# A change to a kernel

A Trainium2 kernel in raw Bass. Each change is traced through the code before it is run; then its result is given, and at the end why.

## The inputs

From the reference program:

~~~python
D_MODEL = 2048
BATCH = 1
SEQ = 256
DEPTH = 1
GRID_W = 64
D_ATTN = D_MODEL // 2
HEAD_DIM = 128
N_ATTN_HEADS = D_ATTN // HEAD_DIM
WIN_R = 8
WIN_C = 16
D_REC = D_MODEL - D_ATTN
REC_BLOCKS = 8
REC_BLOCK_W = D_REC // REC_BLOCKS
CONV_W = 4
C_RG = 8.0
D_IN_PROJ = 3 * D_ATTN + 2 * D_REC
D_FF = -(-8 * D_MODEL // (3 * 256)) * 256
D_PLE = 256
EPS = 1e-6
NEG_INF = -1e9
GLA_HEADS = 4
GLA_DK = 64
GLA_DV = 128
GLA_GATE_RANK = 16
GLA_TAU = 16.0
GLA_CHUNK = 64
DIL_HEADS = 12
DIL_PATTERNS = ((128, 1), (512, 4), (2048, 16))
ROPE_THETA = 500000.0
ROPE_DIM = HEAD_DIM // 4
MASK_VALUE = -1e30
PEER_HEADS = 8
PEER_NKEYS = 128
PEER_NEXPERTS = PEER_NKEYS * PEER_NKEYS
PEER_QDIM = 256
PEER_TOPK = 16
PEER_TOKEN_BLOCK = 128
GLA_QK_W = GLA_HEADS * GLA_DK
GLA_V_W = GLA_HEADS * GLA_DV
DIL_W = DIL_HEADS * HEAD_DIM
MIX_W = GLA_V_W + DIL_W
IN_SPLITS = (GLA_QK_W, GLA_QK_W, GLA_V_W, GLA_GATE_RANK, GLA_GATE_RANK, GLA_V_W, DIL_W, DIL_W, DIL_W)
IN_W = sum(IN_SPLITS)
def setup_inputs(seed=0):
    out = dict(first_inputs(seed))
    for name, value in second_inputs(seed + 1).items():
        if name != "x":
            out[name + "_2"] = value
    return out
def setup_inputs(seed=0):
    import zlib
    import numpy as np
    out = dict(_drawn_inputs(seed))
    spreads = {}
    factors = {'rpb': 4.123,
     'b_rg_a': 8.0,
     'b_rg_i': 8.0,
     'g_attn_out': 3.862,
     'g_rec_out': 3.746,
     'g_mix_post': 2.938,
     'g_ffn_pre': 3.043,
     'g_ffn_post': 3.99,
     'g_ple_pre': 7.586,
     'g_ple_post': 4.067,
     'norm1_g_2': 5.567,
     'gla_up_f_2': 3.262,
     'gla_bias_f_2': 6.991,
     'gla_up_b_2': 3.577,
     'gla_bias_b_2': 7.076,
     'gla_out_g_2': 25.692,
     'q_norm_g_2': 8.0,
     'k_norm_g_2': 8.0,
     'norm2_g_2': 33.68}
    for name, (base, spread) in spreads.items():
        noise = np.random.default_rng([zlib.crc32(name.encode()), seed]).standard_normal(out[name].shape)
        drawn = base * np.exp(spread * noise) if base else spread * noise
        out[name] = jnp.asarray(drawn.astype(out[name].dtype))
    for name, factor in factors.items():
        out[name] = (out[name] * factor).astype(out[name].dtype)
    return out
~~~

## The kernel

This version passes the check below. Parts that the changes do not touch are left out, as marked.

~~~python
import numpy as np
import concourse.bass as bass
from concourse import mybir
from contextlib import ExitStack
F32 = mybir.dt.float32
F32R = mybir.dt.float32r
U32 = mybir.dt.uint32
BF16 = mybir.dt.bfloat16
ALU = mybir.AluOpType
ACT = mybir.ActivationFunctionType
AX = mybir.AxisListType
P = 128
T = 256
# ... lines 14 to 19 left out
NCH = 512
HD = 128
SCALE = HD ** -0.5
HEADS1 = 8
HEADS2 = 12
# ... lines 25 to 27 left out
PIECE = 1024
STAGES = [("in1", 80), ("out1", 32), ("ffn", 176), ("down", 88), ("gate", 32), ("in2", 96),
          ("out2", 32), ("query", 32), ("peer_down", 256), ("peer_up", 256)]
ROUND0, _n = {}, 0
for _name, _pieces in STAGES:
    ROUND0[_name] = _n // 4
# ... lines 34 to 36 left out
def after(name, pieces):
    return 4 * ROUND0[name] + pieces
# ... lines 39 to 51 left out
def shape_constants():
# ... lines 53 to 69 left out
    col = np.arange(64)
# ... lines 71 to 75 left out
    times = (gap <= 64).astype(np.float32) + (gap % 4 == 0) + (gap % 16 == 0)
    times = times.reshape(TT, P, T).transpose(1, 0, 2).astype(np.float32)
    dil = np.stack([np.where(times == 0, -1e30, 0.0), times], 1).astype(np.float32)
    return c, band, dil
def build(nc, stream, cols, cons, band, dil, x, rpb, w_gates, gains, p_t, w_proj, w_gd, up_fb,
          qk_gain, sub_keys, spill, out):
    ctx = ExitStack()
    with ctx:
# ... lines 84 to 87 left out
        def place(name, shape, at, dt=F32):
            return nc.alloc_sbuf_tensor_at(name, shape, dt, offset=base + at)
# ... lines 90 to 102 left out
        W_AT = RING_AT + 40960
        assert base + W_AT + 131072 <= nc.sbuf_usable_end, (base, nc.sbuf_usable_end)
        xx = place("xx", [P, KB, 2, T], X_AT, F32R)
        xh, xl = xx[:, :, 0, :], xx[:, :, 1, :]
# ... lines 107 to 111 left out
        Z_AT = W_AT + 40960
# ... lines 113 to 115 left out
        def col(name, i, n=1):
            o, _ = COLS[name]
            return cols_sb[:, o + i:o + i + n]
# ... lines 119 to 121 left out
        ps = ctx.enter_context(nc.psum_tensor("ps", [P, 8, 512], F32))
        loaded = [sem(f"loaded{k}") for k in range(4)]
        hi_done, unit_used, half_used = sem("hi_done"), sem("unit_used"), sem("half_used")
        lo_done = [sem(f"lo_done{k}") for k in range(4)]
        free_d, free_a = sem("free_d"), sem("free_a")
        x_hi, x_lo = sem("x_hi"), sem("x_lo")
# ... lines 128 to 138 left out
        at_s, at_b, at_m, at_e, at_p, at_t, at_c, at_o, at_f = (sem(n) for n in (
# ... lines 140 to 149 left out
        g_pe, g_dve, g_act = sem("gla_pe"), sem("gla_dve"), sem("gla_act")
        qk_reduced, qk_ms, qk_rt, qk_ready, qk_turned, q_copied, k_copied = (
            sem(n) for n in ("qk_reduced", "qk_ms", "qk_rt", "qk_ready",
                             "qk_turned", "q_copied", "k_copied"))
        got_dil, got_keys = sem("got_dil"), sem("got_keys")
# ... lines 155 to 198 left out
        CSP = 104
# ... lines 200 to 206 left out
        qn, kn, vn = (place(n, [P, TT, HEADS2 * HD], Z_AT + 12288 * k)
                      for k, n in enumerate(("qn", "kn", "vn")))
        qk_n = (qn, kn)
        GZ = Z_AT + 36864
        qa_t = place("qa_t", [P, 2, T], GZ)
        ka_t = place("ka_t", [P, 2, T], GZ + 2048)
        va = place("va", [P, TT, GLA_W], GZ + 4096)
        sra = place("sra", [P, TT, GLA_W], GZ + 8192)
        g1, g2, g3, g4 = (place(f"g{k + 1}", [P, 4, T], GZ + 12288 + 4096 * k) for k in range(4))
        kst = place("kst", [P, TT, 4, P], GZ + 12288)
        sc_t = place("sc_t", [P, 4, 512], GZ + 28672)
        state = place("state", [P, 2, 3, 2, P], GZ + 36864)
        o_n = place("o_n", [P, TT, GLA_W], GZ + 43008)
        sqt = place("sqt", [P, TT, NCH], GZ + 47104)
        rope_t = place("rope_t", [P, 4, 12, 16], GZ + 47104)
        qkg = place("qkg", [P, 2, HD], GZ + 51200)
        wgd = place("wgd", [P, KB, 32], GZ + 28672)
        wgd_h = place("wgd_h", [P, KB, 32], GZ + 28672 + 2048, F32R)
        wgd_l = place("wgd_l", [P, KB, 32], GZ + 28672 + 4096, F32R)
        gd_t = place("gd_t", [32, T], GZ + 28672 + 6400)
        up = place("up", [32, 512], GZ + 28672 + 7424)
        q_t2 = place("q_t2", [P, HEADS2, T], W_AT + 16384)
# ... lines 229 to 234 stand in the diff
        sc_rest = place("sc_rest", [P, 32, NKEY], W2_AT + 24576)
        cand = place("cand", [P, 16, 256], W2_AT)
        cand_rest = place("cand_rest", [P, 16, 256], W2_AT + 24576)
        pick = place("pick", [P, 256, 16], W2_AT + 24576)
        R_AT = W2_AT + 40960
        top = place("top", [P, 32, 16], R_AT)
# ... lines 241 to 295 left out
        def tr_slot(s):
            return ps[:, 4 + s % 4, (s // 4) * T:(s // 4) * T + T]
        @block.sync
        def _(sp):
# ... lines 300 to 308 left out
            for b in range(8):
                sp.wait_ge(fin_done, b + 1)
                tt, c = out_part(b)
                sp.dma_start(out[tt * P:(tt + 1) * P, c * NCH:(c + 1) * NCH],
                             hx_end[:, tt, c * NCH:(c + 1) * NCH]).then_inc(out_stored, 16)
# ... lines 314 to 331 left out
        def _(act):
# ... lines 333 to 336 left out
            def take_hi(i, k, first=False):
                if isinstance(i, int) and (i, k) in ahead:
                    return
                act.wait_ge(loaded[k], i * 16 + 16)
                if not first:
                    act.wait_ge(unit_used, i * 4 + (k - 3))
                nc.scalar.activation(hi[:, k, :], raw[:, k, :], ACT.Copy).then_inc(hi_done, 1)
            def take_ahead(i, *ks):
                for k in ks:
                    take_hi(i, k)
                    ahead.add((i, k))
            def norm(n, gain, following=None):
# ... lines 349 to 365 left out
                for kb in range(KB):
                    act.wait_ge(tr_done, 16 * n + kb + 1)
                    nc.scalar.activation(xh[:, kb, :], tr_slot(kb % 8), ACT.Copy,
                                         scale=col(gain, kb)).then_inc(x_hi, 1)
# ... lines 370 to 372 left out
            nc.scalar.activation(st(LAMW, 16), st(LAMW, 16), ACT.Exp, scale=-1.0).then_inc(soft_e, 1)
# ... lines 374 to 379 left out
            def tanh_group(g, n):
                z, which = g // 2, g % 2
# ... lines 382 to 386 left out
                nc.scalar.activation(to, ps[:, 4 + n // 2, (n % 2) * T:(n % 2) * T + T], ACT.Tanh,
                                     scale=0.5, bias=st(BA2 + 16 * which + 8 * z + n))\
                    .then_inc(tanh_done, 1)
            def decay(z, n):
# ... lines 391 to 398 left out
                nc.scalar.activation(th_a[:, z, n, :], th_a[:, z, n, :], ACT.Exp,
                                     scale=st(CSP + 16 + c), bias=st(CSP + 16 + c))\
# ... lines 401 to 405 left out
            def gelu(b):
                act.wait_ge(unit_used, after("in1", 18 + 2 * b))
                nc.scalar.activation(yg[:, b, :], t_bank(b % 4), ACT.Gelu_apprx_tanh)\
                    .then_inc(free_a, 1)
# ... lines 410 to 412 left out
            def attend(n0, heads, slots, times):
                s_sb, p_sb_, pt = slots
                def exps(h):
                    n = n0 + h
                    act.wait_ge(at_m, n + 1)
                    for qt in range(TT):
                        if times is None:
# ... lines 420 to 428 left out
                def copy_turned(h):
                    n = n0 + h
                    act.wait_ge(at_t, n + 1)
                    if h >= 2:
                        act.wait_ge(at_o, n - 1)
# ... lines 434 to 443 stand in the diff
                nc.scalar.activation(mo_r[:, branch, :], mo_r[:, branch, :], ACT.Sqrt)\
                    .then_inc(mo_rt, 1)
            def mo_split(branch):
                act.wait_ge(mo_ready, 1 + branch)
                src, kb0 = ((xc, 8), (attn_t, 0))[branch]
                for n in range(8):
                    nc.scalar.activation(xh[:, kb0 + n, :], src[:, n, :], ACT.Copy,
                                         scale=col("g_mo", kb0 + n)).then_inc(x_hi, 1)
            exps, copy_turned = attend(0, HEADS1, at1, None)
# ... lines 453 to 467 left out
            for h in range(HEADS1 - 2):
                task(57 + 4 * h, exps, h)
                task(59 + 4 * h, copy_turned, h)
            for u in range(4, 80):
                take_hi(u // 4, u % 4)
# ... lines 473 to 481 left out
            act.wait_ge(unit_used, after("in1", 80))
# ... lines 483 to 486 left out
            act.wait_ge(x_lo, 32)
            act.dma_start(gbc[:], gains[0]).then_inc(got_gain, 16)
            def post_squares(name):
                per = 22 if name == "down" else 8
                a0 = {"out1": 8, "down": 56}[name]
                def squares(where):
                    pair = where % 2
                    act.wait_ge(unit_used, after(name, per * (where + 1)))
                    if where >= 2:
                        act.wait_ge(free_a, a0 + where - 1)
# ... lines 497 to 500 left out
                    ins.then_inc(free_a, 1)
# ... lines 502 to 518 left out
            def silu(f, s):
                act.wait_ge(gate_summed, f + 1)
                act.wait_ge(prod_done, f - 1) if not isinstance(f, int) or f >= 2 else None
                nc.scalar.activation(sil[:, s, :], t_bank(4 + 2 * s), ACT.Silu).then_inc(free_a, 1)
# ... lines 523 to 560 left out
            def sigmoids(c):
                act.wait_ge(unit_used, after("gate", 8 * c + 8))
# ... lines 563 to 568 left out
                ins.then_inc(free_a, 1)
# ... lines 570 to 599 left out
            def decays():
# ... lines 601 to 603 left out
                for d in range(2):
                    nc.scalar.activation(st(GDEC + 8 * d, 8).rearrange("p (m c) -> p m c", c=4),
                                         last_of(d), ACT.Exp, scale=1.0 / 16)
                nc.scalar.activation(g4[:], g4[:], ACT.Exp, scale=1.0 / 16).then_inc(g_act, 1)
            def silu_r():
                act.wait_ge(unit_used, after("in2", 24))
                for tt in range(TT):
                    ins = nc.scalar.activation(sra[:, tt, :], ps[:, 2 + tt, :], ACT.Silu)
                ins.then_inc(free_a, 1)
            def qk_squares(c):
                act.wait_ge(unit_used, after("in2", 32 + 8 * c))
# ... lines 615 to 621 left out
                ins.then_inc(free_a, 1)
            def qk_root(which):
                act.wait_ge(qk_ms, which + 1)
                nc.scalar.activation(st(SRT, 24), st(SRT, 24), ACT.Sqrt).then_inc(qk_rt, 1)
            def o_squares():
# ... lines 627 to 629 left out
            def o_root():
                act.wait_ge(g_dve, 10)
                nc.scalar.activation(st(GRT, 8), st(GRT, 8), ACT.Sqrt).then_inc(g_act, 1)
            def q_copy(h):
                act.wait_ge(qk_turned, h + 1)
                nc.scalar.activation(q_t2[:, h, :], tr_slot(h % 8), ACT.Copy).then_inc(q_copied, 1)
# ... lines 636 to 647 stand in the diff
            act.wait_ge(g_pe, 7)
# ... lines 649 to 670 stand in the diff
                    take_hi(i + ROUND0["query"], k)
            act.wait_ge(spilled, 16)
            def expert_gelu(j, bank):
                if isinstance(j, int) and j >= GATE0:
                    act.wait_ge(down_summed, j - GATE0 + 1)
                    n, v = gated_before(j), expert_sum(j)
                else:
                    act.wait_ge(unit_used, j * 2 + after("peer_down", 2))
# ... lines 679 to 685 left out
                ins.then_inc(free_a, 1)
            r0 = ROUND0["peer_down"]
            def gelu_rounds(j0, r, first=False):
                for half in range(2):
                    for k in range(2):
                        take_hi(r + half, k)
                    if not (first and half == 0):
                        expert_gelu(j0 + (2 * half - 1), (2 * half - 1) % 4)
                    for k in range(2, 4):
                        take_hi(r + half, k)
                    expert_gelu(j0 + 2 * half, 2 * half)
            gelu_rounds(0, r0, True)
            with act.Fori(1, 7) as i:
# ... lines 699 to 708 left out
            act.wait_ge(unit_used, after("peer_up", 0))
            act.dma_start(hx_end[:], spill).then_inc(got_h, 16)
            def up_round(i, first=False, half=0):
                for k in range(4):
                    if not first:
                        act.wait_ge(unit_used, i * 4 + after("peer_up", k - 3))
# ... lines 715 to 717 left out
                    nc.scalar.activation(hg_h[:, k, :], h, ACT.Copy).then_inc(hh_done, 1)
# ... lines 719 to 727 left out
        def _(dve):
# ... lines 729 to 731 left out
            def norm(n, gain):
# ... lines 733 to 742 left out
                for kb in range(KB):
                    dve.wait_ge(x_hi, 16 * BUILD[n] + kb + 1)
                    V.scalar_tensor_tensor(out=xl[:, kb, :], in0=tr_slot(kb % 8),
                                           scalar=col(gain, kb), in1=xh[:, kb, :].bitcast(F32),
                                           op0=ALU.mult, op1=ALU.subtract).then_inc(x_lo, 1)
# ... lines 748 to 767 left out
            V.tensor_scalar(st(BA2, 32), col("b_a", 0, 32), 0.5, None, ALU.mult).then_inc(dch, 1)
# ... lines 769 to 772 left out
            def block_sum(b, to):
                dve.wait_ge(unit_used, after("in1", 2 * b + 2))
                V.tensor_reduce(to, both_sums(b % 4), AX.X, ALU.add).then_inc(free_d, 1)
            for n in range(8):
                block_sum(n, xr[:, n, 2:258])
                dve.wait_ge(free_d, n + 1)
# ... lines 779 to 800 left out
            def v_copy(c):
                dve.wait_ge(unit_used, after("in1", 40 + 8 * c))
                for tt in range(TT):
                    ins = V.tensor_copy(v_n[:, tt, c * NCH:(c + 1) * NCH], ps[:, 2 * c + tt, :])
                ins.then_inc(free_d, 1)
# ... lines 806 to 834 left out
            dve.wait_ge(free_a, 8)
# ... lines 836 to 838 left out
            def attend(n0, heads, slots, bias_of, times):
                s_sb, p_sb_, pt = slots
                def first(h):
# ... lines 842 to 845 left out
                    V.scalar_tensor_tensor(
                        out=s_sb[:, h % 2], in0=ps[:, 4 + h % 2, :].rearrange(
                            "p (a b) -> p a b", a=2), scalar=SCALE if times is None else 1.0,
                        in1=bias_of(h), op0=ALU.mult, op1=ALU.add).then_inc(at_b, 1)
# ... lines 850 to 871 left out
            def head_out(h):
                dve.wait_ge(at_o, h + 1)
# ... lines 874 to 884 left out
            def mo_mean(branch):
                dve.wait_ge(mo_sum, branch + 1)
                V.tensor_scalar(mo_r[:, branch, :], ps[:, SUM_BANK[branch], 0:T], 1.0 / 1024, EPS,
                                ALU.mult, ALU.add).then_inc(mo_ms, 1)
# ... lines 889 to 894 left out
            def mo_lo(branch, blocks):
                src, kb0 = ((xc, 8), (attn_t, 0))[branch]
                for n in blocks:
                    dve.wait_ge(x_hi, 16 + 8 * branch + n + 1)
                    V.scalar_tensor_tensor(out=xl[:, kb0 + n, :], in0=src[:, n, :],
                                           scalar=col("g_mo", kb0 + n),
                                           in1=xh[:, kb0 + n, :].bitcast(F32), op0=ALU.mult,
                                           op1=ALU.subtract).then_inc(x_lo, 1)
# ... lines 903 to 929 left out
            def post_chunks(name, n):
                dve.wait_ge(got_gain, 16 * (n + 1))
                for c in range(4):
                    dve.wait_ge(free_a, {"out1": 8, "down": 56}[name] + c + 1)
# ... lines 934 to 941 left out
                    ins.then_inc(free_d, 1)
                chain.wait()
            def post(n, frees):
                dve.wait_ge(free_d, frees)
# ... lines 946 to 954 left out
            def hidden(f, s, first=False):
                dve.wait_ge(unit_used, f * 4 + after("ffn", 2))
                V.tensor_reduce(t_bank(4 + 2 * s), both_sums(2 * s), AX.X, ALU.add)\
                    .then_inc(gate_summed, 1)
                dve.wait_ge(unit_used, f * 4 + after("ffn", 4))
                V.tensor_reduce(t_bank(5 + 2 * s), both_sums(2 * s + 1), AX.X, ALU.add)\
                    .then_inc(up_summed, 1)
                dve.wait_ge(free_a, f + 13)
# ... lines 963 to 970 left out
                V.tensor_tensor(hid_l[:, bass.ds(f, 1), :].rearrange("p a t -> p (a t)")
# ... lines 972 to 974 left out
                                ALU.subtract).then_inc(free_d, 1)
                dve.wait_ge(free_d, f + 31)
# ... lines 977 to 983 left out
            for c in range(4):
                dve.wait_ge(free_a, 60 + c + 1)
# ... lines 986 to 1006 left out
            V.tensor_tensor(wgd_l[:], wgd[:], wgd_h[:].bitcast(F32), ALU.subtract).then_inc(g_dve, 1)
            dve.wait_ge(g_pe, 1)
            V.tensor_copy(gd_t[:], ps[0:32, 4, 0:T]).then_inc(g_dve, 1)
            def t_copy(b, to):
                dve.wait_ge(unit_used, after("in2", 2 * b + 2))
                V.tensor_reduce(to, both_sums(b), AX.X, ALU.add).then_inc(free_d, 1)
# ... lines 1013 to 1038 left out
            def n_copy(n, to):
                dve.wait_ge(unit_used, after("in2", 16 + 8 * n))
                for tt in range(TT):
                    ins = V.tensor_copy(to(tt), ps[:, 2 * (n % 2) + tt, :])
                ins.then_inc(free_d, 1)
            def qk_chunk(c):
                dve.wait_ge(free_a, 66 + c)
                n_copy(2 + c, lambda tt: qk_n[c // 3][:, tt, (c % 3) * NCH:(c % 3 + 1) * NCH])
            def qk_reduce(c):
                dve.wait_ge(free_a, 66 + c)
# ... lines 1049 to 1055 left out
            def qk_mean(which):
                dve.wait_ge(qk_reduced, 3 * which + 3)
                if which:
                    dve.wait_ge(qk_ready, 1)
                V.tensor_scalar(st(SRT, 24), st(SSQ + 24 * which, 24), 1.0 / HD, EPS, ALU.mult,
                                ALU.add).then_inc(qk_ms, 1)
            def qk_normalise(which):
                dve.wait_ge(qk_rt, which + 1)
                inv = st(SSQ + 24 * which, 24)
                link(V.reciprocal(inv, st(SRT, 24)))
                if which == 0:
                    link(V.tensor_scalar(inv, inv, SCALE, None, ALU.mult))
                full = qk_n[which][:].rearrange("p a (h e) -> p (a h) e", e=HD)
                link(V.tensor_tensor(full, full, inv.unsqueeze(2).to_broadcast([P, 24, HD]),
                                     ALU.mult))
                link(V.tensor_tensor(full, full, qkg[:, which, :].unsqueeze(1).to_broadcast(
                    [P, 24, HD]), ALU.mult))
                for tt in range(TT):
                    v = qk_n[which][:, tt, :].rearrange("p (h e) -> p h e", e=HD)
                    x1, x2 = v[:, :, 0:16], v[:, :, 16:32]
                    cos, sin = (con(n)[:, 16 * tt:16 * tt + 16].unsqueeze(1).to_broadcast(
                        [P, 12, 16]) for n in ("cos", "sin"))
                    for k, (a, b) in enumerate(((x1, cos), (x2, sin), (x2, cos), (x1, sin))):
                        chain.inc(V.tensor_tensor(rope_t[:, k], a, b, ALU.mult))
                    chain.wait()
                    chain.inc(V.tensor_tensor(x1, rope_t[:, 0], rope_t[:, 1], ALU.subtract))
                    ins = V.tensor_tensor(x2, rope_t[:, 2], rope_t[:, 3], ALU.add)
                    if tt == 0:
                        link(ins)
                ins.then_inc(qk_ready, 1)
# ... lines 1086 to 1115 left out
            def states(d):
                dve.wait_ge(g_pe, 5 + d)
                for n in range(3):
                    c = n if d == 0 else 3 - n
                    for half in range(2):
                        at, m = inc_at(d, c, half), 2 * d + half
                        for hd in range(2):
                            rows = slice(64 * hd, 64 * hd + 64)
                            add = at[rows, hd * P:(hd + 1) * P]
# ... lines 1125 to 1141 left out
            qk_normalise(0)
# ... lines 1143 to 1153 left out
            link(V.tensor_reduce(st(GSS, 8), g3[:].rearrange("p a (b e) -> p (a b) e", e=HD),
                                 AX.X, ALU.add))
            V.tensor_scalar(st(GRT, 8), st(GSS, 8), 1.0 / HD, EPS, ALU.mult, ALU.add)\
                .then_inc(g_dve, 1)
            qk_chunk(5)
            qk_reduce(5)
            qk_mean(1)
            dve.wait_ge(g_act, 5)
            link(V.reciprocal(st(GSS, 8), st(GRT, 8)))
            o_v = o_n[:].rearrange("p a (h e) -> p (a h) e", e=HD)
# ... lines 1164 to 1184 stand in the diff
            first(0)
# ... lines 1186 to 1200 stand in the diff
                    ins.then_inc(free_d, 1)
            dve.wait_ge(h_new, 8)
            norm(4, "g_n2")
            for b in range(KB):
                dve.wait_ge(unit_used, after("query", 2 * b + 2))
                V.tensor_reduce(qry_t[:, b, :], both_sums(b % 4), AX.X, ALU.add)\
                    .then_inc(free_d, 1)
# ... lines 1208 to 1272 left out
            for part in range(2):
                dve.wait_ge(gate_split, 2 * part + 1)
                V.tensor_tensor(gate_rest[:], gate_rest[:] if part else ps[:, 6, 0:T],
                                gate_t[:, :, part], ALU.subtract).then_inc(gate_split, 1)
# ... lines 1277 to 1294 left out
            def gate_block(j):
                n = gated_before(j)
                dve.wait_ge(free_a, 72 + j)
# ... lines 1298 to 1300 left out
            def block_sums(j):
                dve.wait_ge(unit_used, after("peer_down", 2 * j + 2))
                if j >= GATE0 + 2:
                    dve.wait_ge(free_a, 70 + j)
# ... lines 1305 to 1307 left out
            def gate_tokens(m):
                dve.wait_ge(gmat_done, m + 1)
                j = GATE0 + m + 1
                dve.wait_ge(free_a, 71 + j)
# ... lines 1312 to 1341 left out
            def add_residual(b):
                tt, c = out_part(b)
                v = hx_end[:, tt, c * NCH:(c + 1) * NCH]
                V.tensor_tensor(v, ps[:, b, :], v, ALU.add).then_inc(fin_done, 1)
# ... lines 1346 to 1349 left out
            dve.wait_ge(unit_used, after("peer_up", 128))
# ... lines 1351 to 1355 left out
            dve.wait_ge(unit_used, PIECES)
# ... lines 1357 to 1359 left out
        def _(pe):
# ... lines 1361 to 1371 left out
            def t_block(i, k0, bank, norm=None, wide=True):
                for half in range(2):
                    if norm is not None:
                        turn(norm, (range(12), range(12, KB))[half])
                        pe.wait_ge(x_lo, 16 * BUILD[norm] + 8 + 8 * half)
                    k = k0 + half
                    for j in range(8):
                        if j % 4 == 0:
                            ready(i, k, j // 4)
                        kb = 8 * half + j
# ... lines 1382 to 1389 left out
                        if j == 7:
                            ins.then_inc(unit_used, 1)
            def n_piece(i, k, pair, kb0, first, last, a=None):
                ah, al = a or (xh, xl)
                for j in range(2):
                    ready(i, k, j)
                    for tt in range(TT):
                        act_ = [m[:, kb0 + j, tt * P:(tt + 1) * P] for m in (ah, al)]
                        w = [m[:, s, j * NCH:(j + 1) * NCH] for m, s in ((hi, k), (lo, k % 2))]
                        ins = exact(ps[:, 2 * pair + tt, :], act_, w, NCH, first and j == 0,
                                    last and j == 1)
                    ins.then_inc((half_used, unit_used)[j], 1)
            def n_chunk(i, pair, norm=None, between=None):
                for q in range(8):
                    if norm is not None and q % 4 == 0:
                        turn(norm, (range(12), range(12, KB))[q // 4])
                        pe.wait_ge(x_lo, 16 * BUILD[norm] + 8 + 2 * q)
                    if between and q == 4:
                        between()
                    n_piece(i + q // 4, q % 4, pair, 2 * q, q == 0, q == 7)
            BUILD = [0, 2, 3, 4, 6]
            def turn(n, kbs):
                for kb in kbs:
                    if kb % 8 == 0:
                        pe.wait_ge(xn_done, 4 * n + 2 + kb // 4)
                    if kb >= 4:
                        pe.wait_ge(x_lo, 16 * BUILD[n] + kb - 3)
# ... lines 1417 to 1423 left out
            def gates(g):
                z, which = g // 2, g % 2
# ... lines 1426 to 1434 left out
            for b in range(16):
                if b >= 12:
                    pe.wait_ge(free_a, b - 11)
                elif b >= 4:
                    pe.wait_ge(free_d, b - 3)
# ... lines 1440 to 1442 left out
            for c in range(2):
                pe.wait_ge(free_a, 6 + 2 * c)
# ... lines 1445 to 1452 left out
            def attend(n0, heads, slots, q_of, k_of, v_of, exp_sem):
# ... lines 1454 to 1471 left out
                def heads_out(h):
# ... lines 1473 to 1478 left out
                    ins.then_inc(at_o, 1)
# ... lines 1480 to 1484 left out
            for m in range(16):
                pe.wait_ge(free_d, 9 + m // 2 if m < 4 else 10 + m - 3)
# ... lines 1487 to 1489 left out
                if m >= 2 and m % 2 == 0:
                    pe.wait_ge(free_d, 10 + m)
# ... lines 1492 to 1496 left out
            pe.wait_ge(free_d, 26)
# ... lines 1498 to 1501 left out
            pe.wait_ge(at_b, HEADS1)
# ... lines 1503 to 1508 left out
            def both(d0, a0):
                def free(c):
                    if c >= 2:
                        pe.wait_ge(free_d, d0 + c - 1)
                        pe.wait_ge(free_a, a0 + c - 1)
                return free
            pe.wait_ge(x_lo, 32)
            pe.wait_ge(free_a, 8)
            pe.wait_ge(mo_ms, 2)
            n_stage("out1", both(26, 8))
            pe.wait_ge(free_a, 12)
            r0 = ROUND0["ffn"]
            def ffn_blocks(i, first=False):
                for s in range(2):
                    pe.wait_ge(free_a, i * 2 + (11 + s))
                    t_block(i * 2 + (r0 + s), 0, 2 * s, norm=1 if first and s == 0 else None)
                    pe.wait_ge(free_d, i * 2 + (29 + s))
# ... lines 1526 to 1529 left out
            pe.wait_ge(free_d, 74)
            pe.wait_ge(free_a, 56)
            r0 = ROUND0["down"]
            with pe.Fori(0, 2) as i:
                for c in range(2):
                    pe.wait_ge(free_d, i * 2 + (73 + c))
                    pe.wait_ge(free_a, i * 2 + (55 + c))
# ... lines 1537 to 1547 left out
            for c in range(4):
                if c == 0:
                    pe.wait_ge(free_d, 78)
                    pe.wait_ge(free_a, 60)
                elif c >= 2:
                    pe.wait_ge(free_a, 60 + c - 1)
# ... lines 1554 to 1559 left out
            pe.wait_ge(free_a, 64)
# ... lines 1561 to 1600 left out
            def gla_out():
                pe.wait_ge(g_dve, 8)
                for tt in range(TT):
                    for h in range(4):
# ... lines 1605 to 1611 left out
                        for c in (2 * tt, 2 * tt + 1):
                            for d in range(2):
                                before = c - 1 if d == 0 else 2 - c
                                if before < 0:
                                    continue
                                half = slice(64 * (c % 2), 64 * (c % 2) + 64)
                                ins = plain(ps[half, bank, at_:at_ + P],
                                            g2[rows, 2 * d + h // 2, 64 * c:64 * c + 64],
# ... lines 1620 to 1628 stand in the diff
                            pe.wait_ge(q_copied, n - 3)
                        else:
                            pe.wait_ge(k_copied, n - 3 - HEADS2)
                    for tt in range(TT):
                        ins = M.transpose(tr_slot(n % 8)[:, tt * P:(tt + 1) * P],
# ... lines 1634 to 1643 stand in the diff
                n_chunk(r0 + 2 + 2 * n, n % 2)
                if n in then:
                    then[n]()
# ... lines 1647 to 1679 stand in the diff
                t_block(ROUND0["query"] + b // 2, 2 * (b % 2), b % 4, norm=4 if b == 0 else None)
            def scores_of_keys(tt):
                for r in range(16):
                    ins = plain(ps[:, 4 + r // 4, (r % 4) * P:(r % 4 + 1) * P],
                                qry_t[:, r, tt * P:(tt + 1) * P], keys_t[:, r, :], True, True)
                ins.then_inc(key_scores, 1)
            pe.wait_ge(free_d, 111)
            pe.wait_ge(got_keys, 16)
            scores_of_keys(0)
            r0 = ROUND0["peer_down"]
            def down_blocks(i, after_block=None, wide=False, summed=False):
                for j in range(4):
                    if summed:
                        pe.wait_ge(down_summed, i * 4 + (j - 3 - GATE0))
                    else:
                        pe.wait_ge(free_a, i * 4 + (71 + j - 3))
# ... lines 1696 to 1700 left out
            with pe.Fori(1, 3) as i:
# ... lines 1702 to 1704 left out
            with pe.Fori(3, 8) as i:
# ... lines 1706 to 1731 left out
            def up_piece(i, k, half, first=False, last=False):
                pe.wait_ge(hl_done, i * 4 + (k + 1))
                for n in range(2):
                    ready(i + r0, k, n)
                    for tt in range(TT):
                        ins = exact(ps[:, 4 * half + 2 * tt + n, :],
                                    [m[:, k, tt * P:(tt + 1) * P] for m in (hg_h, hg_l)],
                                    [m[:, q, n * NCH:(n + 1) * NCH]
                                     for m, q in ((hi, k), (lo, k % 2))], NCH, first, last)
                        if tt == 1:
                            ins.then_inc((half_used, unit_used)[n], 1)
            r0 = ROUND0["peer_up"]
# ... lines 1744 to 1746 left out
            with pe.Fori(1, 31) as i:
# ... lines 1748 to 1753 left out
            with pe.Fori(33, 63) as i:
                for k in range(4):
                    up_piece(i, k, 1)
            for k in range(4):
                up_piece(63, k, 1, last=k == 3)
def pieces_t(w, blocks):
    w = w.reshape(2, 8, P, -1, P)[:, :, :, blocks]
    return w.transpose(3, 0, 2, 1, 4).reshape(-1, P, PIECE)
# ... lines 1762 to 1767 stand in the diff
            gla_up_f_2, gla_bias_f_2, gla_up_b_2, gla_bias_b_2, gla_out_g_2, q_norm_g_2,
            k_norm_g_2, w_out_2, norm2_g_2, peer_w_query_2, peer_sub_keys_2, peer_down_2,
            peer_up_2):
    c, band, dil = shape_constants()
    win, win2 = w_in[0], w_in_2[0]
    gate_up = np.stack([pieces_t(w_ffn_gate[0], np.arange(FB)).reshape(FB, 2, P, PIECE),
                        pieces_t(w_ffn_up[0], np.arange(FB)).reshape(FB, 2, P, PIECE)], 1)
    rest = np.concatenate([win2[:, 512:1024], win2[:, 1056:]], 1)
    down = peer_down_2[0].reshape(P, NKEY, 2, 8, P).transpose(1, 2, 4, 3, 0)
    up = peer_up_2[0].reshape(P, NKEY, 2, PIECE).transpose(2, 1, 0, 3)
    stream = np.concatenate([
        pieces_t(win, np.r_[24:40]), pieces_n(win, 2048, 2),
# ... lines 1780 to 1786 stand in the diff
    def columns(*vectors):
        return np.concatenate([v.reshape(-1, P) for v in vectors]).T
    cols = columns(g_mix_pre, g_ffn_pre, g_ple_pre, norm1_g_2, norm2_g_2, g_attn_out, g_rec_out,
                   gla_out_g_2, conv_w, conv_b, b_rg_a, b_rg_i, lam, gla_bias_f_2, gla_bias_b_2)
    col_, row = np.arange(64), np.arange(4)
    gap = col_[None, :] - col_[:, None] + 15
# ... lines 1793 to 1795 left out
    wide = wide.transpose(1, 3, 0, 2, 4).reshape(TT, P, HEADS1, T).transpose(1, 2, 0, 3)
# ... lines 1797 to 1800 left out
    return {
# ... lines 1802 to 1808 left out
        "w_gates": np.concatenate([w_rg_a[0].reshape(16, P, P), w_rg_i[0].reshape(16, P, P)])
        .transpose(1, 0, 2),
        "gains": gains,
        "p_t": p[0, 0].T.reshape(2, P, T).transpose(1, 0, 2),
        "w_proj": w_ple_proj[0].reshape(2, P, D).transpose(1, 0, 2),
        "w_gd": win2[:, 1024:1056].reshape(KB, P, 32).transpose(1, 0, 2),
# ... lines 1815 to 1834 left out
~~~

## The check

Each version is built for the chip and then run in the instruction-level simulator with its race detector on. The run must end, and the outputs must be finite and agree with the reference within bounds. A version can fail by a data race, a semaphore race, a deadlock, NaN or inf, wrong values, a read of memory that it has not written, or a refusal by the build. The simulator fills memory that was never written with NaN and refuses most reads of bytes that still belong to an earlier tile.

## Change 1, to the kernel above

~~~diff
--- before.py
+++ after.py
@@ -229,6 +229,11 @@
         k_t2 = place("k_t2", [P, HEADS2, T], W_AT + 28672)
         dil_sb = place("dil_sb", [P, 2, TT, T], GZ + 12288)
         at2 = [place(f"at2_{i}", [P, 2, TT, T], GZ + 16384 + 4096 * i) for i in range(3)]
+        xg = place("xg", [P, 4, 2, T], GZ, F32R)
+        xq = place("xq", [P, HEADS2, 2, T], Z_AT, F32R)
+        ATT0, ATT_PIECES = 80, 32
+        def att_out(s):
+            return (s - 16) // 2, s % 2
         W2_AT = W_AT + 65536
         qry_t = place("qry_t", [P, KB, T], W2_AT)
         keys_t = place("keys_t", [P, KB, NKEY], W2_AT + 16384)
@@ -434,10 +439,6 @@
                     nc.scalar.activation(pt[:, h % 2, :, :],
                                          ps[:, 6, :].rearrange("p (a b) -> p a b", a=2),
                                          ACT.Copy).then_inc(at_c, 1)
-                    if times is not None:
-                        act.wait_ge(at_o, n + 1)
-                        nc.scalar.activation(xh[:, 4 + h, :], ps[:, 7, 0:T], ACT.Copy)\
-                            .then_inc(x_hi, 1)
                 return exps, copy_turned
             def mo_root(branch):
                 act.wait_ge(mo_ms, branch + 1)
@@ -636,12 +637,12 @@
             act.wait_ge(got_in2, 48)
             nc.scalar.activation(wgd_h[:], wgd[:], ACT.Copy).then_inc(g_act, 1)
             tasks = {11: [(log_sigmoid_parts,)], 15: [(decays,)], 27: [(silu_r,)],
-                     61: [(qk_root, 0)], 69: [(o_squares,)], 72: [(o_root,)], 83: [(qk_root, 1)]}
+                     61: [(qk_root, 0)], 69: [(o_squares,)], 72: [(o_root,)], 77: [(qk_root, 1)]}
             for c in range(6):
                 tasks[35 + 8 * c] = [(qk_squares, c)]
             for h in range(HEADS2):
                 tasks[75].append((q_copy, h))
-            for u in range(96):
+            for u in range(ATT0 + 4):
                 take_hi(ROUND0["in2"] + u // 4, u % 4)
                 for f, *a in tasks.get(u, []):
                     f(*a)
@@ -649,22 +650,34 @@
             act.dma_start(dil_sb[:], dil).then_inc(got_dil, 16)
             for kb in range(4):
                 act.wait_ge(g_pe, 8 + kb)
-                nc.scalar.activation(xh[:, kb, :], tr_slot(kb), ACT.Copy, scale=col("g_gla", kb))\
+                nc.scalar.activation(xg[:, kb, 0, :], tr_slot(kb), ACT.Copy, scale=col("g_gla", kb))\
                     .then_inc(x_hi, 1)
+            def att_hi(s):
+                u = ATT0 + s
+                if s < ATT_PIECES:
+                    take_hi(ROUND0["in2"] + u // 4, u % 4)
+            def head_hi(h):
+                act.wait_ge(at_o, HEADS1 + h + 1)
+                nc.scalar.activation(xq[:, h, 0, :], ps[:, 7, 0:T], ACT.Copy).then_inc(x_hi, 1)
             exps, copy_turned = attend(HEADS1, HEADS2, at2, dil_sb)
+            att_hi(4)
             exps(0)
+            att_hi(5)
+            att_hi(6)
             for h in range(HEADS2):
                 if h + 1 < HEADS2:
                     exps(h + 1)
                 copy_turned(h)
-                if 1 <= h <= 4:
-                    take_ahead(ROUND0["out2"], h - 1)
-            act.dma_start(keys_t[:], sub_keys).then_inc(got_keys, 16)
+                att_hi(7 + 2 * h)
+                head_hi(h)
+                att_hi(8 + 2 * h)
+            att_hi(ATT_PIECES - 1)
             nc.scalar.activation(st(WARM), ones[:, 0:1], ACT.Sqrt)
-            with act.Fori(1, 8) as i:
+            with act.Fori(4, 8) as i:
                 for k in range(4):
                     take_hi(i + ROUND0["out2"], k)
             norm(4, "g_n2", "query")
+            act.dma_start(keys_t[:], sub_keys).then_inc(got_keys, 16)
             act.dma_start(spill, hx[:]).then_inc(spilled, 16)
             with act.Fori(1, 8) as i:
                 for k in range(4):
@@ -1164,21 +1177,19 @@
             link(V.tensor_tensor(o_v, o_v, st(GSS, 8).unsqueeze(2).to_broadcast([P, 8, HD]),
                                  ALU.mult))
             V.tensor_tensor(o_n[:], o_n[:], sra[:], ALU.mult).then_inc(g_dve, 1)
+            qk_normalise(1)
             n_copy(8, lambda tt: vn[:, tt, 0:NCH])
-            qk_normalise(1)
-            n_copy(9, lambda tt: vn[:, tt, NCH:2 * NCH])
+            for kb in range(4):
+                dve.wait_ge(x_hi, 80 + kb + 1)
+                V.scalar_tensor_tensor(out=xg[:, kb, 1, :], in0=tr_slot(kb), scalar=col("g_gla", kb),
+                                       in1=xg[:, kb, 0, :].bitcast(F32), op0=ALU.mult,
+                                       op1=ALU.subtract).then_inc(x_lo, 1)
             for h in range(HEADS2):
                 dve.wait_ge(qk_turned, HEADS2 + h + 1)
                 V.tensor_copy(k_t2[:, h, :], tr_slot((HEADS2 + h) % 8)).then_inc(k_copied, 1)
-            n_copy(10, lambda tt: vn[:, tt, 2 * NCH:3 * NCH])
-            for kb in range(4):
-                dve.wait_ge(x_hi, 80 + kb + 1)
-                V.scalar_tensor_tensor(out=xl[:, kb, :], in0=tr_slot(kb), scalar=col("g_gla", kb),
-                                       in1=xh[:, kb, :].bitcast(F32), op0=ALU.mult,
-                                       op1=ALU.subtract).then_inc(x_lo, 1)
             def head_out2(h):
                 dve.wait_ge(x_hi, 80 + 4 + h + 1)
-                V.tensor_tensor(xl[:, 4 + h, :], ps[:, 7, 0:T], xh[:, 4 + h, :].bitcast(F32),
+                V.tensor_tensor(xq[:, h, 1, :], ps[:, 7, 0:T], xq[:, h, 0, :].bitcast(F32),
                                 ALU.subtract).then_inc(x_lo, 1)
             dve.wait_ge(got_dil, 16)
             first, second = attend(HEADS1, HEADS2, at2, lambda h: dil_sb[:, 0], dil_sb[:, 1])
@@ -1186,15 +1197,19 @@
             for h in range(HEADS2):
                 if h + 1 < HEADS2:
                     first(h + 1)
+                if h == 2:
+                    n_copy(9, lambda tt: vn[:, tt, NCH:2 * NCH])
+                if h == 6:
+                    n_copy(10, lambda tt: vn[:, tt, 2 * NCH:3 * NCH])
                 second(h)
                 if h:
                     head_out2(h - 1)
             head_out2(HEADS2 - 1)
             for c in range(4):
-                dve.wait_ge(unit_used, after("out2", 8 * c + 8))
+                dve.wait_ge(unit_used, after("out2", (15, 16, 24, 32)[c]))
                 for tt in range(TT):
                     v = hx[:, tt, c * NCH:(c + 1) * NCH]
-                    ins = V.tensor_tensor(v, ps[:, 2 * (c % 2) + tt, :], v, ALU.add)
+                    ins = V.tensor_tensor(v, ps[:, 2 * ((c + 1) % 2) + tt, :], v, ALU.add)
                     if c == 3:
                         ins.then_inc(h_new, 1)
                 if c < 3:
@@ -1620,9 +1635,9 @@
                                             state[rows, d, before, h // 2, :], False, True,
                                             skip_group_check=True)
                 ins.then_inc(g_pe, 1)
-            def turn_qk(which):
+            def turn_qk(which, heads=range(HEADS2)):
                 pe.wait_ge(qk_ready, which + 1)
-                for h in range(HEADS2):
+                for h in heads:
                     n = HEADS2 * which + h
                     if n >= 4:
                         if n - 4 < HEADS2:
@@ -1634,10 +1649,10 @@
                                           qk_n[which][:, tt, h * P:(h + 1) * P], ident)
                     ins.then_inc(qk_turned, 1)
             waits = [(80, 0), (82, 0), (83, 0), (0, 65), (84, 66), (85, 67), (86, 68), (87, 69),
-                     (88, 70), (89, 71), (90, 0)]
+                     (88, 70)]
             then = {1: scores_in_chunks, 3: turn_key_states, 4: lambda: increments(0),
                     5: lambda: increments(1), 6: gla_out}
-            for n in range(11):
+            for n in range(9):
                 for s_, v_ in zip((free_d, free_a), waits[n]):
                     if v_:
                         pe.wait_ge(s_, v_)
@@ -1647,33 +1662,66 @@
                 if n == 7:
                     pe.wait_ge(g_dve, 9)
                     turn_qk(0)
-                if n == 9:
-                    turn_qk(1)
             pe.wait_ge(g_dve, 11)
-            pe.wait_ge(k_copied, HEADS2)
+            pe.wait_ge(q_copied, HEADS2)
             for kb in range(4):
                 for tt in range(TT):
                     ins = M.transpose(tr_slot(kb)[:, tt * P:(tt + 1) * P],
                                       o_n[:, tt, kb * P:(kb + 1) * P], ident)
                 ins.then_inc(g_pe, 1)
+            def out2_inputs(q):
+                if q < 2:
+                    return (xg[:, :, 0, :], xg[:, :, 1, :]), 2 * q
+                return (xq[:, :, 0, :], xq[:, :, 1, :]), 2 * q - 4
+            def out2_piece(i, k, c, q):
+                a, kb0 = out2_inputs(q)
+                n_piece(i, k, (c + 1) % 2, kb0, q == 0, q == 7, a)
+            def att_piece(s):
+                u = ATT0 + s
+                i, k = ROUND0["in2"] + u // 4, u % 4
+                if s < 16:
+                    if s == 0:
+                        pe.wait_ge(free_d, 89)
+                        pe.wait_ge(free_a, 71)
+                    if s == 8:
+                        pe.wait_ge(free_d, 90)
+                    q = s % 8
+                    n_piece(i, k, (s // 8 + 1) % 2, 2 * q, q == 0, q == 7)
+                else:
+                    q, c = att_out(s)
+                    if q == 0:
+                        pe.wait_ge(free_d, 91 + c)
+                    pe.wait_ge(x_lo, 80 + 2 * q + 2)
+                    out2_piece(i, k, c, q)
+            att_piece(0)
+            turn_qk(1, range(4))
             pe.wait_ge(x_lo, 84)
-            pe.wait_ge(free_d, 92)
+            turn_qk(1, range(4, 8))
+            att_piece(1)
+            turn_qk(1, range(8, HEADS2))
+            att_piece(2)
+            pe.wait_ge(k_copied, HEADS2)
             scores, turned, heads_out = attend(
                 HEADS1, HEADS2, at2, lambda h: q_t2[:, h, :], lambda h: k_t2[:, h, :],
                 lambda h, kt: vn[:, kt, h * P:(h + 1) * P], lambda h: pe.wait_ge(x_lo, 84 + h))
             scores(0)
             scores(1)
+            att_piece(3)
+            att_piece(4)
             for h in range(HEADS2):
                 turned(h)
+                att_piece(5 + 2 * h)
                 if h + 2 < HEADS2:
                     scores(h + 2)
                 heads_out(h)
-            pe.wait_ge(x_lo, 96)
+                att_piece(6 + 2 * h)
+            for s in range(5 + 2 * HEADS2, ATT_PIECES):
+                att_piece(s)
             r0 = ROUND0["out2"]
-            for c in range(4):
-                if c >= 2:
-                    pe.wait_ge(free_d, 92 + c - 1)
-                n_chunk(r0 + 2 * c, c % 2)
+            for c in range(2, 4):
+                pe.wait_ge(free_d, 92 + c - 1)
+                for q in range(8):
+                    out2_piece(r0 + 2 * c + q // 4, q % 4, c, q)
             for b in range(KB):
                 if b >= 4:
                     pe.wait_ge(free_d, 95 + b - 3)
@@ -1762,6 +1810,9 @@
 def pieces_n(w, first, chunks):
     w = w[:, first:first + chunks * NCH].reshape(-1, 2, P, chunks, NCH)
     return w.transpose(3, 0, 2, 1, 4).reshape(-1, P, PIECE)
+def pieces_two(w):
+    w = w[:, 0:2 * NCH].reshape(-1, 2, P, 2, NCH)
+    return w.transpose(0, 3, 2, 1, 4).reshape(-1, P, PIECE)
 def lay_out(x, p, g_mix_pre, w_in, rpb, conv_w, conv_b, w_rg_a, b_rg_a, w_rg_i, b_rg_i, lam,
             g_attn_out, g_rec_out, w_out, g_mix_post, g_ffn_pre, w_ffn_gate, w_ffn_up, w_ffn_down,
             g_ffn_post, g_ple_pre, w_ple_gate, w_ple_proj, g_ple_post, norm1_g_2, w_in_2,
@@ -1780,7 +1831,8 @@
         pieces_t(win, np.stack([np.arange(8), np.arange(8, 16)], 1).reshape(-1)),
         pieces_n(w_out[0], 0, 4), gate_up.reshape(-1, P, PIECE), pieces_n(w_ffn_down[0], 0, 4),
         pieces_n(w_ple_gate[0], 0, 4), pieces_t(win2[:, 0:512], np.arange(4)),
-        pieces_n(rest, 0, 11), pieces_n(w_out_2[0], 0, 4),
+        pieces_n(rest, 0, 11), pieces_two(w_out_2[0]),
+        pieces_n(w_out_2[0], 2 * NCH, 2),
         pieces_t(peer_w_query_2[0], np.arange(KB)), down.reshape(-1, P, PIECE),
         up.reshape(-1, P, PIECE)])
     assert stream.shape[0] == PIECES
~~~

### Trace

1. Hunks in order.
- New buffers are `xg` (GZ, 8192 B) and `xq` (Z_AT, 24576 B), plus `ATT0`, `ATT_PIECES` and `att_out`.
- The head output copy leaves `copy_turned`.
- ACT: `qk_root(1)` moves to task 77, the `take_hi` loop stops at u=83, and `xg` highs, `att_hi` and `head_hi` are added. `Fori(4, 8)` replaces `Fori(1, 8)`, and the keys DMA moves after `norm(4)`.
- DVE: `qk_normalise(1)` now precedes `n_copy(8)`. The `xg` lows precede the k copies, `n_copy(9)` and `n_copy(10)` sit inside the head loop, and the out2 adds get new counts and banks.
- PE: `turn_qk` takes a head range. The projection loop stops at 9 chunks, and 32 pieces are interleaved with transposes and attention.
- Host: `pieces_two` reorders the first 16 out2 pieces.

2. Do the new buffers hit live bytes? `xg` covers `qa_t`, `ka_t` and `va`. ACT writes it after `g_pe` 8, which PE reaches after `g_dve` 11 and `gla_out`, so the GLA reads are past. `xq` ends at Z_AT+24576, exactly where `vn` begins, and covers `qn` and `kn`. `head_hi(0)` waits `at_o` 9, which PE signals after all of `turn_qk`. `keys_t` is Z_AT+40960 = GZ+4096, on the upper half of `xg`. Its DMA now follows `norm(4)` on ACT, whose `tr_done` waits need PE transposes that come after the last out2 piece. These overlaps are ordered.

3. Stream layout. in2 has 96 pieces, so u=80..95 are chunks 9 and 10, and u=96..111 are out2 pieces 0..15. `pieces_two` yields index 2q+c, and `att_out(16)`=(0,0), `att_out(17)`=(0,1), `att_out(31)`=(7,1). The remaining `pieces_n(w_out_2[0], 2 * NCH, 2)` gives chunks 2 and 3. ACT takes s=0..3 in the loop, then 4, 5, 6, then 7+2h and 8+2h up to 30, then 31. Rounds 4..7 follow. Every piece is taken once. PE does 0..4, then 5+2h and 6+2h up to 28, then 29..31.

4. Banks 0..3. Chunk 9 (s 0..7) uses pair 1 and `n_copy(9)` reads banks 2,3. Chunk 10 uses pair 0, and `n_copy(10)` reads banks 0,1. `free_d` 89 precedes s=0 and 90 precedes s=8. Out2 c=0 goes to pair 1 after 91, and c=1 to pair 0 after 92. c=2 waits 93 and c=3 waits 94, after the adds of c=0 and c=1. The last piece of c=0 is out2 index 14, so count 15 is right; the others are 16, 24 and 32. The DVE bank formula matches.

5. Are activations ready? q=0 waits `x_lo` 82, q=1 waits 84, q=2 waits 86 (heads 0,1), and q=7 waits 96. `out2_inputs(2)` gives index 0 and q=7 gives index 10, covering heads 10 and 11. `xg` and `xq` are written by ACT and DVE before these counts.

6. `vn` lost its explicit wait on 92. Heads 0..3 need `n_copy(8)`, which precedes the `xg` lows on the FIFO DVE; `x_lo` 84 is waited on. Head 4 needs `n_copy(9)`, issued before `second(2)`. Head 8 needs `n_copy(10)`, issued before `second(6)`. PE's `turned(h)` depends on the softmax product of head h; its exact wait line is left out. If that product is signalled by `second(h)`, the copies precede it.

7. Deadlock? `qk_root(1)` at u=77 needs `qk_mean(1)`, which needs `qk_squares(5)` at u=75 and `o_squares` at u=69. `take_hi` at 77 needs piece 73, in chunk 8, which PE reaches after `turn_qk(0)`. In the head loop DVE at h=2 needs piece 7; PE runs it at h=1 before `scores(3)`, which `first(3)` needs. DVE at h=6 needs piece 15, run at PE h=5 before `scores(7)`. Piece 17 at h=6 needs `free_d` 92, made before `second(6)`. ACT's `att_hi(8 + 2 * h)` needs piece 4+2h, done by PE at trip h-1 (piece 4 before the loop). The last trip takes 29 and 30, needing 25 and 26, both from trip 10. No cycle appears; the lo producer is left out.

8. Banks 4..7 around the transposes. `tr_slot(s)` is `ps[:, 4 + s % 4, (s // 4) * T...]`, so slots s and s+4 are two halves of one bank. PE transposes `o_n` into slots 0..3 on all 128 partitions. ACT reads `tr_slot(kb)` into `xg` high, and DVE reads it again for the low half, raising `x_lo` to 84.
PE next runs `att_piece(0)` and then `turn_qk(1, range(4))`, before `pe.wait_ge(x_lo, 84)`. There n=12..15 use slots 4..7, banks 4..7 again. Do the waits inside keep the readers away?

9. For n=12, `n - 4 < HEADS2`, so the wait is `q_copied` 9; for n=15 it is `q_copied` 12. Both were already met by `pe.wait_ge(q_copied, HEADS2)`. `qk_ready` 2 is raised by `qk_normalise(1)`, which DVE issues before `n_copy(8)` and so before the `xg` lows. `att_piece(0)` waits only `free_d` 89, `free_a` 71 and its weights, hi 80 being taken before the `xg` copies. So neither ACT's read of bank 4 at columns 0..255 nor DVE's is ordered against PE's write to columns 256..511. The same holds for banks 5, 6 and 7.

10. Are disjoint columns enough? The Trainium skill's PSUM page says two engines on the same bank and quadrant collide even at disjoint columns, and asks for guards by bank. The existing code keeps this: with eight slots it still lags by four (`x_lo` at kb-3, `q_copied` at n-3), so the other half of a bank is drained before a write. The old order waited for `k_copied` 12 before the `o_n` transposes, with no k transpose after them. The new order breaks that lag for exactly these four.

11. The second and third groups: n=16 writes slot 0 after `x_lo` 84 and `k_copied` 1, so bank 4 is drained; n=20 waits `k_copied` 5. `scores(0)` in bank 4 follows `k_copied` 12, and `heads_out` in bank 7 follows `x_lo` 84+h. Only `turn_qk(1, range(4))` is exposed.

12. Weighing. Layout, counts, aliases and the interleaving hold. The one fault is a PSUM bank conflict between PE's transposes of k heads 0..3 and the ACT/DVE reads of the `o_n` transposes. Bytes are disjoint, so a byte-only detector would miss it, and actual overlap depends on timing. With bank conflicts counted as races, the forecast is a data race.

Verdict before the run: it fails with a data race (chance of passing: 27 in 100).

### Result

The version failed with a data race.

~~~text
PsumBankConflict: PSUM bank conflict (core 0): Activation READ(ps) and the earlier PE WRITE(ps) both use PSUM bank 4, partitions 0-31, and nothing orders them: the earlier instruction is PE instruction #7399 and engine Activation is only synchronized with PE instructions through #7379.
Prior Instruction I-11330 :  PE Matmult out=[dt.float32@ps_set+2432:[[4096, 128], [1, 128]]] in=[dt.float32@cons_sb_49_set:[[960, 128], [1, 128]], dt.float32@kn_95_set+1536:[[3072, 128], [1, 128]]] start_tensor_calc=True stop_tensor_calc=True is_transpose=True tile_size=(128, 128) tile_position=(0, 0)  update:S[qk_turned]++1
Current Instruction I-1746 : ACT Activation wait:S[gla_pe]>=8 out=[dt.float32r@xg_123_set:[[2048, 128], [1, 256]]] in=[dt.float32@ps_set+2048:[[4096, 128], [1, 256]], 0, dt.float32@cols_sb_50_set+96:[[192, 128], [1, 1]], 0] func=ActivationFunctionType.Copy  update:S[x_hi]++1
~~~

## Trying a fix

Steps 8 and 9 found it: the PE write at `ps_set+2432` is the second half of slot 4, from `turn_qk(1, range(4))`, unordered with ACT's `xg` read of slot 0, `ps_set+2048`, also bank 4. Moving `pe.wait_ge(x_lo, 84)` ahead drains both readers of banks 4 to 7.

~~~diff
--- before.py
+++ after.py
@@ -1695,6 +1695,6 @@
                     out2_piece(i, k, c, q)
             att_piece(0)
+            pe.wait_ge(x_lo, 84)
             turn_qk(1, range(4))
-            pe.wait_ge(x_lo, 84)
             turn_qk(1, range(4, 8))
             att_piece(1)
~~~

Each `xg` low waits for its high, so `x_lo` 84 orders both ACT's and DVE's reads before slots 4 to 7 are written. Those 84 counts need `g_pe` 11, chunk 8 and `qk_normalise(1)`, none of which needs a k transpose, so no cycle arises. No count or address moves. The remaining risk lies in left-out attention waits or the lo producer, which the first fault may have hidden. Chance of passing: 88 in 100.

The patched version passed the check.

The pass confirms that with `pe.wait_ge(x_lo, 84)` ahead of `turn_qk(1, range(4))` no bank conflict is left and the run ends; it was not run on a chip. The patch cures the fault and keeps the change's interleaving. It gives up the overlap of k heads 0 to 3 with the reads of the turned `o_n`. Waits in the loop of `turn_qk` over k heads 0 to 3, for `x_lo` 81 to 84, one count per bank, would also order them; that form was not run.

## Why change 1 failed

The rule that decides the case is that guards go by bank × quadrant, not by address; it is on the Trainium skill's PSUM page. Before the change, all k transposes came before the `o_n` transposes, with `pe.wait_ge(k_copied, HEADS2)` between them, and `x_lo` was waited on before attention reused the banks.

By that page a chip is exposed too: overlapping accesses raise `PSUM_COLLISION` and can return wrong data. Whether they would overlap there was not tried.

The trace in hindsight. The forecast was right, and steps 8 to 10 decided it. The message confirms bank 4 with ACT as reader; it does not name DVE or banks 5 to 7. Step 6 rests on the left-out wait before the value products, step 7 on the left-out producer of the low parts, and step 11 on the left-out body of `scores`. Since the patched version keeps the layout, the counts and the interleaving, its pass speaks for them and for the absence of deadlock in steps 2 to 7. The message also settles step 12's doubt about a byte-only detector: the checker counts by bank and by 32 partitions.

To carry over. When transposes into half-bank slots are moved next to another user of the same banks, check that each write is ordered after the other engines' latest reads and writes anywhere in its bank on the same quadrants, the other half included, and whether an inherited wait count has already been met.
